# A change to a kernel

A Trainium2 kernel in raw Bass. Each change is traced through the code before it is run; then its result is given, and at the end why.

## The inputs

From the reference program:

~~~python
D_MODEL = 1024
BATCH = 1
SEQ = 512
DEPTH = 1
D_POOL = D_MODEL // 2
POOL_WINDOWS = (2, 4, 8, 16)
N_POOL_GROUPS = len(POOL_WINDOWS)
POOL_GROUP_DIM = D_POOL // N_POOL_GROUPS
V_HEAD_DIM = 64
N_HEADS = (D_MODEL // 2) // V_HEAD_DIM
D_ATTN = N_HEADS * V_HEAD_DIM
D_MIX = D_POOL + D_ATTN
QK_NOPE_DIM = 64
QK_ROPE_DIM = 32
QK_DIM = QK_NOPE_DIM + QK_ROPE_DIM
Q_LORA_RANK = D_MODEL // 4
KV_LORA_RANK = D_MODEL // 8
ROPE_THETA = 10000.0
Q_BLOCK = 128
D_IN_PROJ = D_POOL + Q_LORA_RANK + KV_LORA_RANK + QK_ROPE_DIM
N_EXPERTS = 32
TOP_K = 4
D_EXPERT = D_MODEL
SWIGLU_ALPHA = 1.702
SWIGLU_LIMIT = 7.0
MOE_BLOCK = 128
RMS_EPS = 1e-6
H_A = 4
DK_A = 128
DV_A = 128
W_A = H_A * DV_A
CONV_W = 4
CHUNK = 64
H_B = 4
R_KV = 128
DV_B = 128
W_B = H_B * DV_B
H_IDX = 8
D_IDX = 64
TOPK_MAX = 256
N_BUCKETS = 32
MAX_EXACT = 16
MAX_DIST = 128
EPS = 1e-6
SPLITS = (3 * W_A, W_A, H_A, H_A, H_B * R_KV, R_KV, W_B, H_IDX * D_IDX, D_IDX, H_IDX)
D_IN = 3792
def setup_inputs(seed=0):
    out = dict(first_inputs(seed))
    for name, value in second_inputs(seed + 1).items():
        if name != "x":
            out[name + "_2"] = value
    return out
def setup_inputs(seed=0):
    import zlib
    import numpy as np
    out = dict(_drawn_inputs(seed))
    spreads = {}
    factors = {'b_gate_up': 8.0,
     'b_down': 8.0,
     'b_ada_2': 4.433,
     'g_gdn_2': 14.35,
     'g_kv_2': 8.0,
     'rel_bias_2': 2.917,
     'g_post_2': 3.882}
    for name, (base, spread) in spreads.items():
        noise = np.random.default_rng([zlib.crc32(name.encode()), seed]).standard_normal(out[name].shape)
        drawn = base * np.exp(spread * noise) if base else spread * noise
        out[name] = __import__('jax').numpy.asarray(drawn.astype(out[name].dtype))
    for name, factor in factors.items():
        out[name] = (out[name] * factor).astype(out[name].dtype)
    return out
~~~

## The kernel

This version passes the check below. Parts that the changes do not touch are left out, as marked.

~~~python
import math
from contextlib import ExitStack
import numpy as np
import concourse.bass as bass
from concourse import mybir
P = 128
F32, BF16, F16 = mybir.dt.float32, mybir.dt.bfloat16, mybir.dt.float16
F32R = mybir.dt.float32r
I32, U32 = mybir.dt.int32, mybir.dt.uint32
ALU = mybir.AluOpType
ACT = mybir.ActivationFunctionType
AX = mybir.AxisListType.X
S, D = 512, 1024
T, KT = S // P, D // P
EPS = 1e-6
# ... lines 16 to 20 left out
D_IN1 = D_POOL + QLAT + KVLAT + ROPE
# ... lines 22 to 29 stand in the diff
D_IN2 = 3792
# ... lines 31 to 34 left out
VEC = {}
# ... lines 36 to 63 left out
    half = ROPE // 2
# ... lines 65 to 85 left out
class Place:
    def __init__(self, base, at, end):
        self.base, self.at, self.end = base, at, end
    def align(self):
        self.at += -self.at % 8
        return self.at
    def take(self, *shape, dt=F32, parts=P):
        n = int(np.prod(shape))
        words = n if dt not in (BF16, F16) else (n + 1) // 2
        assert self.at + words <= self.end, (self.at, words, self.end)
        ap = self.base[0:parts, self.at:self.at + words]
        self.at += words
        if dt != F32:
            ap = ap.bitcast(dt)
        if len(shape) == 2:
            ap = ap.rearrange("p (a b) -> p a b", a=shape[0])
        if len(shape) == 3:
            ap = ap.rearrange("p (a b c) -> p a b c", a=shape[0], b=shape[1])
        return ap
RING = CHUNKS * 2048
REST = 28632
PARTS_AT = REST - 2 * (PARTS - EARLY) * 2048
def build(nc, a, out):
    with ExitStack() as ctx:
        sems, stages = {}, []
        def sig(name):
            if name not in sems:
                sems[name] = nc.alloc_semaphore(f"{name}_{len(stages)}")
            return sems[name]
        def retire(kept=""):
# ... lines 116 to 119 left out
        ring = ctx.enter_context(nc.sbuf_tensor("ring", [P, RING], F32))
        rest = ctx.enter_context(nc.sbuf_tensor("rest", [P, REST], F32))
# ... lines 122 to 128 left out
        hi = parts[0:EARLY] + parts[2 * EARLY:EARLY + PARTS]
        lo = parts[EARLY:2 * EARLY] + parts[EARLY + PARTS:]
# ... lines 131 to 136 stand in the diff
        m["mod_scale"] = keep.take(KT)
        m["mod_shift"] = keep.take(KT)
# ... lines 139 to 148 left out
        m["first_free"] = keep.at
        m["gateT"] = keep.take(T, P, parts=E)
# ... lines 151 to 157 stand in the diff
        first_block(nc, a, m)
        retire(("chunk_loaded", "rows_loaded"))
# ... lines 160 to 164 left out
def con(m, name, n, parts=P):
    return m["con"][0:parts, CON[name]:CON[name] + n]
def col(m, name, n=0, parts=P):
    at = VEC[name] + n
    return m["vecT"][0:parts, at:at + 1]
class Chain:
    def __init__(self, eng, sem):
        self.eng, self.sem, self.n = eng, sem, 0
    def link(self, ins):
        self.n += 1
        ins.then_inc(self.sem, 1)
        self.eng.wait_ge(self.sem, self.n)
def newton(nc, chain, y, v, tmp):
    chain.link(nc.vector.scalar_tensor_tensor(out=tmp, in0=v, scalar=-0.5, in1=y, op0=ALU.mult, op1=ALU.mult))
    chain.link(nc.vector.tensor_tensor(tmp, tmp, y, ALU.mult))
    return nc.vector.scalar_tensor_tensor(out=y, in0=tmp, scalar=1.5, in1=y, op0=ALU.add, op1=ALU.mult)
def first_block(nc, a, m):
    sig, bank, ring, rest, x = m["sig"], m["bank"], m["ring"], m["rest"], m["x"]
    keep = Place(rest, m["first_free"], REST)
    ident, ones = con(m, "ident", P), con(m, "ones", P)
# ... lines 185 to 187 left out
    xn = head.take(T, D)
    hT = head.take(KT, S)
# ... lines 190 to 226 left out
    ss, ssv, ssi, sst = (small[:, 4 * n:4 * n + 4] for n in range(4))
# ... lines 228 to 232 left out
    half = small[:, 156:157]
# ... lines 234 to 238 left out
    list_hot, xg = f["hot"], f["xg"]
    room = Place(rest, m["room"][0], m["room"][1])
    gateT, b_down = m["gateT"], m["b_down"]
    logits, picked, ranks, total = (room.take(T, E) for _ in range(4))
    hot, hot2 = (room.take(T * TOPK, E) for _ in range(2))
# ... lines 244 to 253 stand in the diff
    POOL_TURNS = [2 + 5 * g for g in range(GROUPS)]
# ... lines 255 to 261 left out
    with nc.Block() as block:
        @block.sync
        def _(sp):
# ... lines 265 to 267 left out
            rows = [("g_attn", a["g_attn_norm"].rearrange("l (r q) -> (l r) q", q=P)),
# ... lines 269 to 364 left out
                chain.link(nc.gpsimd.tensor_copy(pick[r, :], con(m, "ident", P)[r, 32 * q:32 * q + 32]))
# ... lines 366 to 680 left out
        def _(dve):
# ... lines 682 to 699 left out
                V.tensor_scalar(xn[:, t, :], x[:, t, :], ssi[:, t:t + 1], None, ALU.mult).then_inc(sig("xn_ready"), 1)
# ... lines 701 to 849 left out
            V.tensor_tensor(m["gates"], best[:, :, 0:TOPK], spread(best[:, :, 0], TOPK), ALU.subtract).then_inc(sig("best_ready"), 1)
            chain.link(V.tensor_copy(place_k.rearrange("p (t k) -> p t k", t=T), place_i[:, :, 0:TOPK]))
            chain.link(V.tensor_tensor(hot, repeat(con(m, "iota", E), T * TOPK), spread(place_k, E), ALU.is_equal))
# ... lines 853 to 859 left out
            chain.link(V.tensor_scalar(m["slot"][:, :, 0:E], logits, -1.0, None, ALU.add))
            for t in range(T):
                ins = V.tensor_scalar(list_hot[:, t, :], con(m, "iota", P), m["slot"][:, t, 0:1], None, ALU.is_equal)
# ... lines 863 to 867 left out
            chain.link(V.tensor_reduce(gsum, m["gates"], AX, ALU.add))
            chain.link(V.reciprocal(ginv, gsum))
            chain.link(V.tensor_tensor(m["gates"], m["gates"], spread(ginv, TOPK), ALU.mult))
            chain.link(V.tensor_tensor(hot2, hot, spread(m["gates"].rearrange("p t k -> p (t k)"), E), ALU.mult))
            V.tensor_reduce(total, hot2.rearrange("p (t k) e -> p t e k", t=T), AX, ALU.add).then_inc(sig("gate_by_expert"), 1)
            chain.link(V.tensor_scalar(extra, count, float(P), None, ALU.is_gt))
            chain.link(V.scalar_tensor_tensor(out=extra, in0=count, scalar=2.0 * P, in1=extra, op0=ALU.is_gt, op1=ALU.add))
# ... lines 875 to 883 stand in the diff
            chain.link(V.tensor_tensor(m["mod_shift"], bank[2][:, 0:8], m["vecT"][:, VEC["b_ada"]:VEC["b_ada"] + 8], ALU.add))
            chain.link(V.tensor_tensor(m["mod_scale"], bank[2][:, 8:16], m["vecT"][:, VEC["b_ada"] + 8:VEC["b_ada"] + 16], ALU.add))
            chain.link(V.scalar_tensor_tensor(out=m["mod_scale"], in0=m["mod_scale"], scalar=1.0, in1=m["vecT"][:, VEC["g_pre"]:VEC["g_pre"] + 8], op0=ALU.add, op1=ALU.mult))
# ... lines 887 to 896 left out
def repeat(ap, n):
    return ap.unsqueeze(1).broadcast_to([ap.shape[0], n] + list(ap.shape[1:]))
# ... lines 899 to 905 left out
def load_extra_chunk(sp, a, m, e, c):
    dst = m["ring"][0:P, c * 2048:(c + 1) * 2048]
    if c < 8:
        half, k = c // 4, 2 * (c % 4)
# ... lines 910 to 919 left out
def halve_to(nc, chain, out, ap):
    n = ap.shape[2]
    while n > 2:
        n //= 2
        chain.link(nc.gpsimd.tensor_tensor(ap[:, :, 0:n], ap[:, :, 0:n], ap[:, :, n:2 * n], ALU.add))
# ... lines 925 to 941 stand in the diff
    chain.link(P_.tensor_tensor(le, repeat(upto, MAX_EXTRA), spread(con(m, "iota16", MAX_EXTRA), E), ALU.subtract))
    chain.link(P_.tensor_scalar(le, le, 0.0, None, ALU.is_le))
# ... lines 944 to 947 left out
    chain.link(P_.tensor_tensor(le, le, repeat(r["extra"], MAX_EXTRA), ALU.mult))
    halve_to(nc, chain, bj, le)
    chain.link(P_.tensor_tensor(bj, con(m, "iota16", MAX_EXTRA), bj, ALU.subtract))
    chain.link(P_.tensor_scalar(m["extra"][:, 0:MAX_EXTRA], bj, 1.0, float(P), ALU.add, ALU.mult))
    return P_.tensor_copy(m["extra_i"][:, MAX_EXTRA:MAX_EXTRA + 1], upto[:, E - 1:E])
def expert_places(m, keep):
    f = {}
# ... lines 955 to 961 stand in the diff
# ... lines 962 to 969 left out
    keep.at = m["late_end"]
    m["b_gu"] = keep.take(2 * DE, dt=BF16)
    m["b_gu_end"] = keep.at
# ... lines 973 to 978 stand in the diff
    f = m["f"]
    ident, iota = con(m, "ident", P), con(m, "iota", P)
    b_gu, pick = m["b_gu"], m["pick"]
    hot, xg, xT_hi, xT_lo, sigm, up, act_, actT_hi, actT_lo, y = (
# ... lines 983 to 990 left out
    def wait_used(eng, i, c):
        eng.wait_ge(sig("chunk_used"), CHUNKS * i + c + 1)
    def flat(ap, h):
        return ap[:, 4 * h:4 * h + 4, :].rearrange("p k n -> p (k n)")
    with nc.Block() as block:
        @block.sync
        def _(sp):
            sp.dma_start(m["b_down"], a["b_down"][0]).then_inc(sig("b_down_loaded"), 16)
            sp.sem_inc(sig("y_stored"), 16)
            def store_rows(e):
                sp.wait_ge(sig("y_ready"), e + 3)
                sp.dma_start(m["y_dram"][bass.ts(e, P), :], y).then_inc(sig("y_stored"), 16)
# ... lines 1003 to 1021 left out
# ... lines 1022 to 1038 stand in the diff
                gather_rows(pool, m, f).then_inc(sig("rows_loaded"), 16)
            gather(1)
            store_routes(nc, m, chain)
            store_extra_blocks(nc, m, chain).then_inc(sig("routes_stored"), 1)
            with pool.Fori(1, E) as e:
                pool.wait_ge(sig("index_ready"), e + 2)
                pool.wait_ge(sig("rows_turned"), e + 1)
# ... lines 1046 to 1051 stand in the diff
            act.sem_inc(sig("hi_ready"), EARLY)
# ... lines 1053 to 1069 left out
            def copy_y(i):
                wait_used(act, i, CHUNKS - 1)
                act.wait_ge(sig("y_stored"), 16 * i)
                nc.scalar.activation(y[:, 0:512], bank[6][:], ACT.Copy)
                nc.scalar.activation(y[:, 512:D], bank[7][:], ACT.Copy).then_inc(sig("y_ready"), 1)
# ... lines 1075 to 1109 left out
            for c in (8, 9, 10):
# ... lines 1111 to 1121 stand in the diff
                for t in range(T):
                    ins = nc.tensor.matmul(bank[6][:, 0:1], hot[:, t, :], f["token"][:, t:t + 1], start=(t == 0), stop=(t == T - 1))
                ins.then_inc(sig("index_done"), 1)
            def turn_rows(n):
                pe.wait_ge(sig("rows_loaded"), 16 * n)
# ... lines 1127 to 1191 left out
                    down(i, c)
# ... lines 1193 to 1211 stand in the diff
            V = nc.vector
            dve.sem_inc(sig("lo_ready"), EARLY)
            dve.sem_inc(sig("hot_ready"), 1)
            dve.sem_inc(sig("index_ready"), 1)
            def make_lo(i, c, counts=1):
                dve.wait_ge(sig("hi_ready"), CHUNKS * i + c + 1)
                V.tensor_tensor(lo[c % PARTS], raw(c), hi[c % PARTS].bitcast(F32), ALU.subtract).then_inc(sig("lo_ready"), counts)
            def list_of(e):
                for t in range(T):
                    ins = V.tensor_scalar(hot[:, t, :], iota, m["slot"][:, t, bass.ds(e, 1)], None, ALU.is_equal)
# ... lines 1222 to 1280 left out
            for c in (6, 7):
# ... lines 1282 to 1287 stand in the diff
            for c in (8, 9, 10):
                make_lo(E, c)
# ... lines 1290 to 1298 stand in the diff
def extra_blocks(eng, m):
    return eng.value_load(m["extra_i"][0:1, MAX_EXTRA:MAX_EXTRA + 1], min_val=0, max_val=MAX_EXTRA)
def extra_experts(nc, a, m):
# ... lines 1302 to 1307 stand in the diff
        @block.sync
        def _(sp):
            n = extra_blocks(sp, m)
# ... lines 1311 to 1320 stand in the diff
                    for c in range(CHUNKS):
                        load_extra_chunk(sp, a, m, e, c)
                sp.wait_ge(sig("X_down_done"), n + 1)
# ... lines 1324 to 1327 left out
        def _(pool):
            n = extra_blocks(pool, m)
            with pool.If(n > 0):
                with pool.Fori(0, n) as j:
# ... lines 1332 to 1337 stand in the diff
            act.sem_inc(sig("X_y_ready"), 1)
            with act.If(n > 0):
                with act.Fori(0, n) as j:
                    for h in range(2):
                        act.wait_ge(sig(f"X_rows_turned{h}"), j + 1)
                        nc.scalar.activation(xT[:, 4 * h:4 * h + 4, :].rearrange("p k n -> p (k n)"), bank[4 + h][:], ACT.Copy).then_inc(sig(f"X_xT_ready{h}"), 1)
                    for h in range(2):
                        act.wait_ge(sig(f"X_gate_ready{h}"), j + 1)
                        nc.scalar.activation(sigm[:, h, :], gate[:, h, :], ACT.Sigmoid, scale=ALPHA).then_inc(sig(f"X_sigm_ready{h}"), 1)
# ... lines 1347 to 1368 stand in the diff
                    pe.wait_ge(sig("X_rows_loaded"), 16 * j + 16)
# ... lines 1370 to 1392 left out
                    for c in range(4):
# ... lines 1394 to 1397 left out
                        for k in range(2):
                            for q in range(2):
# ... lines 1400 to 1409 stand in the diff
                    for t in range(T):
                        ins = V.tensor_scalar(hot[:, t, :], iota, m["extra"][:, bass.ds(j, 1)], m["slot"][:, t, bass.ds(e, 1)], ALU.add, ALU.is_equal)
# ... lines 1412 to 1414 left out
                    for h in range(2):
                        dve.wait_ge(sig(f"X_gate_up_done{h}"), j + 1)
# ... lines 1417 to 1420 left out
                        V.tensor_tensor(up[:, h, :], up[:, h, :], gate[:, h, :], ALU.mult).then_inc(sig(f"X_gated{h}"), 1)
# ... lines 1422 to 1427 stand in the diff
    strict, negmask = con(m, "strict", P), con(m, "negmask", P)
# ... lines 1429 to 1432 left out
    state = LT[:, 0].rearrange("p h n -> p (h n)").rearrange("p (h n) -> p h n", h=HA)
# ... lines 1434 to 1441 stand in the diff
    back = Place(ring, 4 * 4096, RING)
# ... lines 1443 to 1446 left out
    diff, decay_row = step_L, cross
# ... lines 1448 to 1465 stand in the diff
    bias = keep.take(HB, S)
# ... lines 1467 to 1472 left out
    ss, ssv, ssi, sst, ss2 = (keep.take(T) for _ in range(5))
    best = keep.take(8)
    half = keep.take(1)
# ... lines 1476 to 1479 left out
    bias_sum, logits, probs = relu, taps[:, :, 0:S], square
# ... lines 1481 to 1486 left out
    def delta_chunk(i, step):
        t, at = divmod(i - 4, 3)
        return t if at == step and 0 <= t < T else None
# ... lines 1490 to 1497 stand in the diff
            sp.dma_start(g_kv, a["g_kv_2"].partition_broadcast(P)).then_inc(sig("g_kv_loaded"), 16)
            sp.dma_start(a_log, a["a_log_2"].partition_broadcast(P)).then_inc(sig("decay_loaded"), 16)
            sp.dma_start(dt_bias, a["dt_bias_2"].partition_broadcast(P)).then_inc(sig("decay_loaded"), 16)
            for n in range(2, len(GROUPS2)):
                if n >= 3:
# ... lines 1503 to 1509 stand in the diff
                    sp.dma_start(m["bias_dram"], bias_row).then_inc(sig("bias_stored"), 16)
                    sp.wait_ge(sig("bias_stored"), 16)
                    for h in range(HB):
                        src = bass.AP(m["bias_dram"].tensor, h * (S + P), [[1, P], [1, S]])
                        sp.dma_start(bias[:, h, :], src).then_inc(sig("bias_loaded"), 16)
# ... lines 1515 to 1530 left out
# ... lines 1531 to 1556 stand in the diff
# ... lines 1557 to 1589 left out
        def _(act):
            chain = Chain(act, sig("D_scalar_own"))
            A = nc.scalar
            def rsqrt(k, y, v):
                act.wait_ge(sig("var_ready"), k + 1)
# ... lines 1595 to 1615 stand in the diff
# ... lines 1616 to 1620 left out
            A.sem_inc(sig("small_ready"), 1)
# ... lines 1622 to 1626 left out
            for i in range(3 * HI):
# ... lines 1628 to 1632 left out
# ... lines 1633 to 1640 stand in the diff
            act.wait_ge(sig("decay_loaded"), 32)
            A.activation(a_log, a_log, ACT.Exp).then_inc(sig("a_exp"), 1)
            A.activation(s2, s2, ACT.Exp, scale=-1.0).then_inc(sig("ab_exp"), 1)
# ... lines 1644 to 1724 left out
            for h in range(HA):
                act.wait_ge(sig("o_logs"), h + 1)
                A.activation(flat(o_inv, h), flat(o_inv, h), ACT.Exp, scale=-0.5).then_inc(sig("rsqrt_ready"), 1)
            for t in range(T):
                for c in range(2):
                    act.wait_ge(sig("mix_done"), 2 * t + c + 1)
                    A.activation(square[:, c, :], bank[2 * (t % 2) + c][:], ACT.Square, accum_out=(ss, ss2)[c][:, t:t + 1]).then_inc(sig("mix_squared"), 1)
                    act.wait_ge(sig("mix_squared"), 2 * t + c + 1)
# ... lines 1733 to 1752 stand in the diff
# ... lines 1753 to 1949 left out
        def _(dve):
            chain = Chain(dve, sig("D_vector_own"))
            V = nc.vector
            def variance(v, s, scale):
                V.tensor_scalar(v, s, scale, EPS, ALU.mult, ALU.add).then_inc(sig("var_ready"), 1)
            def root(k, y, v, t):
# ... lines 1956 to 1980 stand in the diff
# ... lines 1981 to 2177 left out
    sig, bank = m["sig"], m["bank"]
# ... lines 2179 to 2184 left out
        turned = ident if n == 0 else inverseT[:, t, h, :]
        if n < 6:
            nc.tensor.matmul(bank[2 + i % 2][:, o], turned, cross[:, i % 2, h, :], start=True, stop=True, skip_group_check=True)
        ins = nc.tensor.matmul(bank[4 + i % 2][:, o], cross[:, i % 2, h, :], turned, start=True, stop=True, skip_group_check=True)
# ... lines 2189 to 2208 left out
~~~

## The check

Each version is built for the chip and then run in the instruction-level simulator with its race detector on. The run must end, and the outputs must be finite and agree with the reference within bounds. A version can fail by a data race, a semaphore race, a deadlock, NaN or inf, wrong values, a read of memory that it has not written, or a refusal by the build. The simulator fills memory that was never written with NaN and refuses most reads of bytes that still belong to an earlier tile.

## Change 1, to the kernel above

~~~diff
--- before.py
+++ after.py
@@ -22,8 +22,8 @@
 E, TOPK, DE = 32, 4, 1024
 ALPHA, LIMIT = 1.702, 7.0
 MAX_EXTRA = 16
-BLOCKS = E + MAX_EXTRA
 CHUNKS = 12
+SUM_BANKS = (1, 2, 3, 0, 4, 5, 6, 7)
 RAW, PARTS = 4, 6
 EARLY = 4
 HA, HB, HI, DI = 4, 4, 8, 64
@@ -131,6 +131,9 @@
         bank = [ctx.enter_context(nc.psum_tensor(f"bank{n}", [P, 512], F32)) for n in range(8)]
         keep = Place(rest, 0, REST)
         m = {"hi": hi, "lo": lo, "ring": ring, "rest": rest, "rounded": rounded, "bank": bank, "sig": sig}
+        m["results"] = [ring[:, at + n * D:at + (n + 1) * D] for at in (RAW * 2048, (RAW + EARLY) * 2048) for n in range(4)]
+        m["hT"] = ring[:, 12288:16384].rearrange("p (k n) -> p k n", k=KT)
+        m["xg"] = ring[:, 20480:24576].rearrange("p (t d) -> p t d", t=T)
         m["x"] = keep.take(T, D)
         m["con"] = keep.take(NCON)
         m["vecT"] = keep.take(P)
@@ -151,7 +154,7 @@
         m["b_down"] = keep.take(D, parts=E)
         m["free"] = keep.at
         m["h2_dram"] = nc.dram_tensor("h2_rows", [S, D], F32, kind="Internal").ap()
-        m["y_dram"] = nc.dram_tensor("expert_rows", [BLOCKS * P, D], F32, kind="Internal").ap()
+        m["y_dram"] = nc.dram_tensor("expert_rows", [E * P, D], F32, kind="Internal").ap()
         m["bias_dram"] = nc.dram_tensor("bias_by_distance", [HB, S + P], F32, kind="Internal").ap()
         m["late_end"] = m["first_free"] + 9 * D
         m["f"] = expert_places(m, Place(rest, m["free"], PARTS_AT))
@@ -244,10 +247,10 @@
     best, place_k = room.take(T, 8), room.take(T * TOPK)
     place_i = room.take(T, 8, dt=U32)
     picked_b = room.take(T, E, dt=BF16)
-    count, extra, upto, base1, one_e = (room.take(E) for _ in range(5))
+    count, extra, upto, one_e = (room.take(E) for _ in range(4))
     gsum, ginv = room.take(T), room.take(T)
     ej, bj = room.take(MAX_EXTRA), room.take(MAX_EXTRA)
-    m["routes"] = {"hot": hot, "hot2": hot2, "ranks": ranks, "work": logits, "base1": base1, "upto": upto,
+    m["routes"] = {"hot": hot, "hot2": hot2, "ranks": ranks, "work": logits, "total": total, "upto": upto,
                    "extra": extra, "place_k": place_k, "ej": ej, "bj": bj}
     SCALE = QK ** -0.5
     N_ATT = T * H1
@@ -875,9 +878,6 @@
             chain.link(V.scalar_tensor_tensor(out=extra, in0=count, scalar=3.0 * P, in1=extra, op0=ALU.is_gt, op1=ALU.add))
             chain.link(V.memset(one_e, 1.0))
             chain.link(V.tensor_tensor_scan(upto, one_e, extra, 0.0, ALU.mult, ALU.add))
-            chain.link(V.tensor_tensor(base1, upto, extra, ALU.subtract))
-            chain.link(V.tensor_scalar(base1, base1, float(P), float(P * (E - 1)), ALU.mult, ALU.add))
-            chain.link(V.tensor_tensor(base1, base1, con(m, "base0", E), ALU.subtract))
             first_lo(2)
             first_lo(3)
             dve.wait_ge(sig("mod_summed"), 1)
@@ -925,17 +925,24 @@
     chain.link(nc.gpsimd.tensor_tensor(out, ap[:, :, 0], ap[:, :, 1], ALU.add))
 def store_routes(nc, m, chain):
     P_, r = nc.gpsimd, m["routes"]
-    work, ranks, hot, hot2, upto = r["work"], r["ranks"], r["hot"], r["hot2"], r["upto"]
-    chain.link(P_.tensor_scalar(work, ranks, float(P), None, ALU.is_ge))
-    chain.link(P_.tensor_tensor(work, work, repeat(r["base1"], T), ALU.mult))
-    chain.link(P_.tensor_tensor(work, work, ranks, ALU.add))
-    chain.link(P_.tensor_tensor(work, work, repeat(con(m, "base0", E), T), ALU.add))
+    work, ranks, hot, hot2, place_k = r["work"], r["ranks"], r["hot"], r["hot2"], r["place_k"]
+    gates = m["gates"].rearrange("p t k -> p (t k)")
+    chain.link(P_.tensor_copy(m["f"]["total"], r["total"]))
+    chain.link(P_.tensor_scalar(work, ranks, float(P - 1), None, ALU.is_le))
+    chain.link(P_.memset(work[:, :, E - 1], 0.0))
+    chain.link(P_.tensor_tensor(ranks, ranks, repeat(con(m, "base0", E), T), ALU.add))
+    chain.link(P_.tensor_scalar(ranks, ranks, 1.0, None, ALU.add))
+    chain.link(P_.tensor_tensor(work, work, ranks, ALU.mult))
     for k in range(TOPK):
         hk = hot.rearrange("p (t k) e -> p t k e", t=T)[:, :, k, :]
         h2k = hot2.rearrange("p (t k) e -> p t k e", t=T)[:, :, k, :]
         chain.link(P_.tensor_tensor(h2k, hk, work, ALU.mult))
-    halve_to(nc, chain, r["place_k"], hot2)
-    chain.link(P_.tensor_copy(m["dest"].rearrange("p t k -> p (t k)"), r["place_k"]))
+    halve_to(nc, chain, place_k, hot2)
+    kept = hot2[:, 0, 0:T * TOPK]
+    chain.link(P_.tensor_scalar(kept, place_k, 1.0, None, ALU.is_ge))
+    chain.link(P_.tensor_tensor(gates, gates, kept, ALU.mult))
+    chain.link(P_.tensor_scalar(place_k, place_k, 1.0, 0.0, ALU.subtract, ALU.max))
+    chain.link(P_.tensor_copy(m["dest"].rearrange("p t k -> p (t k)"), place_k))
 def store_extra_blocks(nc, m, chain):
     P_, r = nc.gpsimd, m["routes"]
     le, sums, upto, ej, bj = r["hot2"][:, 0:MAX_EXTRA, :], r["hot"][:, 0:MAX_EXTRA, :], r["upto"], r["ej"], r["bj"]
@@ -955,7 +962,7 @@
     def pair(name):
         at = keep.align()
         f[name] = keep.take(KT, P)
-        keep.take(KT, P)
+        f[name + "_second"] = keep.take(KT, P)
         for n, part in enumerate(("_hi", "_lo")):
             f[name + part] = m["rounded"](name + part, "rest", at + n * D, D).rearrange("p (k n) -> p k n", k=KT)
     pair("xT")
@@ -973,6 +980,13 @@
     pair("actT")
     f["y"] = keep.take(D)
     f["spare"] = keep.take(1)
+    f["total"] = keep.take(T, E)
+    m["square_x"], m["square_xg"], m["scale_at"], m["scale_xn"], m["scale_x"], m["var_x"] = (keep.take(T) for _ in range(6))
+    m["half"] = keep.take(1)
+    f["hot_gate"] = f["xg"][:, 0:T * P].rearrange("p (t n) -> p t n", t=T)
+    f["hot_gateT"] = f["xT"][:, 0:4, :]
+    f["g_final"] = f["xT_second"].rearrange("p k n -> p (k n)")
+    f["xn"] = m["rest"][:, m["room"][0]:m["room"][0] + 4 * D].rearrange("p (t d) -> p t d", t=T)
     return f
 def experts(nc, a, m):
     sig, bank, ring = m["sig"], m["bank"], m["ring"]
@@ -1022,17 +1036,20 @@
             for c in range(8, CHUNKS):
                 wait_lo(sp, E - 1, c)
                 load_chunk(sp, a, m, E - 1, c, c % RAW)
+            wait_used(sp, E - 1, 7)
+            sp.dma_start(f["g_final"], a["g_final"].rearrange("(o n) -> o n", o=1).partition_broadcast(P)).then_inc(sig("g_final_loaded"), 16)
             store_rows(E - 2)
+            for t in range(T):
+                sp.wait_ge(sig(f"results_loaded{t}"), 16 * TOPK)
             for n in range(2):
                 for c in (8 + 2 * n, 9 + 2 * n):
                     wait_lo(sp, E, c)
                 load_columns(sp, a, m, n).then_inc(sig(f"slot_loaded{n}"), 16)
-            store_rows(E - 1)
-            sp.wait_ge(sig("y_stored"), 16 * (E + 1))
-            sp.wait_ge(sig("b_down_loaded"), 16)
+            sp.wait_ge(sig("y_stored"), 16 * E)
         @block.gpsimd
         def _(pool):
             chain = Chain(pool, sig("B_pool_own"))
+            chain.link(nc.gpsimd.memset(m["half"], -0.5))
             def gather(e):
                 pool.wait_ge(sig("index_ready"), e + 1)
                 pool.wait_ge(sig("rows_turned"), e)
@@ -1046,6 +1063,15 @@
                 pool.sem_inc(sig("gather_begins"), 1)
                 gather_rows(pool, m, f).then_inc(sig("rows_loaded"), 16)
             pool.wait_ge(sig("rows_loaded"), 16 * (E + 1))
+            wait_used(pool, E - 1, 7)
+            pool.wait_ge(sig("y_stored"), 16 * E)
+            for n in range(T * TOPK):
+                t, k = n // TOPK, n % TOPK
+                if n >= 8:
+                    pool.wait_ge(sig("combined"), n - 7)
+                pool.indirect_dma_start(out=m["results"][n % 8], out_offset=None, in_=m["y_dram"],
+                                        in_offset=bass.IndirectOffsetOnAxis(ap=m["dest"][:, t, k:k + 1].bitcast(U32), axis=0)).then_inc(sig(f"results_loaded{t}"), 16)
+            finish_pool(nc, pool, m, chain, "")
         @block.scalar
         def _(act):
             act.sem_inc(sig("y_ready"), 2)
@@ -1111,11 +1137,17 @@
                 make_hi(E, c, E, (i, c))
             act.wait_ge(sig("act_turned0"), E)
             nc.scalar.activation(flat(actT_hi, 0), bank[4][:], ACT.Copy).then_inc(sig("actT_hi0"), 1)
+            copy_y(i)
             make_hi(E, 11, E, (i, 11))
             act.wait_ge(sig("act_turned1"), E)
             nc.scalar.activation(flat(actT_hi, 1), bank[5][:], ACT.Copy).then_inc(sig("actT_hi1"), 1)
-            copy_y(i)
+            act.wait_ge(sig("last_hot_turned"), 1)
+            nc.scalar.activation(f["hot_gateT"].rearrange("p t n -> p (t n)"), bank[0][:], ACT.Copy).then_inc(sig("last_hotT"), 1)
             copy_y(E)
+            for t in range(T):
+                act.wait_ge(sig("x_summed"), 2 * t + 2)
+                finish_act(nc, act, m, "", t)
+            finish_act(nc, act, m, "", T)
         @block.tensor
         def _(pe):
             def list_rows():
@@ -1193,19 +1225,48 @@
             i = E - 1
             for h in range(2):
                 pe.wait_ge(sig(f"act_ready{h}"), i)
-            pe.wait_ge(sig("y_ready"), i + 1)
             gate_ups(i, i, more=False)
             wait_actT(i)
+            pe.wait_ge(sig("y_ready"), i + 1)
             for c in (8, 9, 10):
                 down(i, c)
             turn_act(0, E)
             down(i, 11, counts=1 + 8)
             turn_act(1, E)
+            pe.wait_ge(sig("last_hot"), 1)
+            for t in range(T):
+                ins = nc.tensor.transpose(bank[0][:, t * P:(t + 1) * P], f["hot_gate"][:, t, :], ident)
+            ins.then_inc(sig("last_hot_turned"), 1)
             pe.wait_ge(sig("y_ready"), E + 1)
             for c in range(8, CHUNKS):
                 if c in (8, 10):
                     pe.wait_ge(sig(f"actT_lo{(c - 8) // 2}"), E)
                 down(E, c)
+            def expert_bias(n):
+                if n == 0:
+                    pe.wait_ge(sig("b_down_loaded"), 16)
+                if n == 3:
+                    pe.wait_ge(sig("last_hotT"), 1)
+                if n == 6:
+                    pe.wait_ge(sig("y_ready"), E + 2)
+                if n == 4:
+                    for h in range(2):
+                        pe.wait_ge(sig(f"actT_lo{h}"), E)
+                nc.tensor.matmul(bank[SUM_BANKS[n]][:], m["gateT"][:, n // 2, :], m["b_down"][:, (n % 2) * 512:(n % 2 + 1) * 512], start=True, stop=False, skip_group_check=True)
+            def last_rows(n):
+                pe.wait_ge(sig("last_hotT"), 1)
+                pe.wait_ge(sig("y_ready"), E + 2)
+                nc.tensor.matmul(bank[SUM_BANKS[n]][:], f["hot_gateT"][:, n // 2, :], y[:, (n % 2) * 512:(n % 2 + 1) * 512], start=False, stop=True, skip_group_check=True).then_inc(sig("last_summed"), 1)
+            expert_bias(0)
+            expert_bias(1)
+            for n in range(2 * T):
+                last_rows(n)
+                if n + 2 < 2 * T:
+                    expert_bias(n + 2)
+                if n == 5:
+                    finish_pe(nc, pe, m, "", 0)
+            for t in range(1, T):
+                finish_pe(nc, pe, m, "", t)
         @block.vector
         def _(dve):
             chain = Chain(dve, sig("B_vector_own"))
@@ -1282,6 +1343,11 @@
                 make_lo(i, c)
             act_lo(0, i)
             act_lo(1, i)
+            dve.wait_ge(sig("routes_stored"), 1)
+            dve.wait_ge(sig("rows_turned"), E)
+            for t in range(T):
+                ins = V.tensor_scalar(f["hot_gate"][:, t, :], iota, m["slot"][:, t, E - 1:E], f["total"][:, t, E - 1:E], ALU.is_equal, ALU.mult)
+            ins.then_inc(sig("last_hot"), 1)
             for c in (8, 9, 10, 11):
                 make_lo(i, c, counts=1 if c < 11 else 1 + 8)
             activate(i)
@@ -1290,9 +1356,86 @@
             act_lo(0, E)
             make_lo(E, 11)
             act_lo(1, E)
+            x = m["x"]
+            dve.wait_ge(sig("routes_stored"), 1)
+            for t in range(T):
+                for k in range(TOPK):
+                    n = t * TOPK + k
+                    dve.wait_ge(sig(f"results_loaded{t}"), 16 * TOPK)
+                    if k:
+                        dve.wait_ge(sig("combined"), n)
+                    V.scalar_tensor_tensor(out=x[:, t, :], in0=m["results"][n % 8], scalar=m["gates"][:, t, k:k + 1], in1=x[:, t, :], op0=ALU.mult, op1=ALU.add).then_inc(sig("combined"), 1)
+                if t:
+                    finish_dve(nc, dve, m, chain, "", t - 1)
+                dve.wait_ge(sig("combined"), TOPK * (t + 1))
+                for c in range(2):
+                    n = 2 * t + c
+                    dve.wait_ge(sig("last_summed"), n + 1)
+                    o = x[:, t, c * 512:(c + 1) * 512]
+                    V.tensor_tensor(o, bank[SUM_BANKS[n]][:], o, ALU.add).then_inc(sig("x_summed"), 1)
+                dve.wait_ge(sig("x_summed"), 2 * t + 2)
+                if t == 0:
+                    dve.wait_ge(sig("g_final_loaded"), 16)
+                final_gain(nc, m, t).then_inc(sig("xg_ready"), 1)
+            finish_dve(nc, dve, m, chain, "", T - 1)
 def gather_rows(pool, m, f):
     return pool.indirect_dma_start(out=f["xg"], out_offset=None, in_=m["h2_dram"],
                                    in_offset=bass.IndirectOffsetOnAxis(ap=f["index"].bitcast(U32), axis=0))
+def final_gain(nc, m, t):
+    return nc.vector.tensor_tensor(m["xg"][:, t, :], m["x"][:, t, :], m["f"]["g_final"], ALU.mult)
+def finish_dve(nc, dve, m, chain, pre, t):
+    sig, V, c = m["sig"], nc.vector, slice(t, t + 1)
+    dve.wait_ge(sig(pre + "squares"), 2 * t + 2)
+    chain.link(V.scalar_tensor_tensor(out=m["scale_at"][:, c], in0=m["square_x"][:, c], scalar=EPS, in1=m["square_xg"][:, c], op0=ALU.mult, op1=ALU.add))
+    V.tensor_scalar(m["scale_at"][:, c], m["scale_at"][:, c], 1.0 / D, EPS * EPS, ALU.mult, ALU.add).then_inc(sig(pre + "scale_at"), 1)
+    if t == T - 1:
+        dve.wait_ge(sig(pre + "scale_xn"), T)
+        V.tensor_scalar(m["f"]["xn"][:, t, :], m["xg"][:, t, :], m["scale_xn"][:, c], None, ALU.mult).then_inc(sig(pre + "xn_last"), 1)
+        dve.wait_ge(sig(pre + "hT_turned"), 2 * T)
+        for k in range(4, KT):
+            o = slice((k - 4) * P, (k - 3) * P)
+            V.tensor_scalar(m["hT"][:, k, t * P:(t + 1) * P], m["bank"][SUM_BANKS[2 * t + 1]][:, o], m["mod_scale"][:, k:k + 1], m["mod_shift"][:, k:k + 1], ALU.mult, ALU.add)
+def finish_pool(nc, pool, m, chain, pre):
+    sig = m["sig"]
+    for t in range(T):
+        c = slice(t, t + 1)
+        pool.wait_ge(sig(pre + "scale_at"), t + 1)
+        nc.gpsimd.tensor_tensor(m["scale_xn"][:, c], m["scale_at"][:, c], m["half"], ALU.pow).then_inc(sig(pre + "scale_xn"), 1)
+    pool.wait_ge(sig(pre + "squares"), 2 * T)
+    chain.link(nc.gpsimd.tensor_scalar(m["var_x"], m["square_x"], 1.0 / D, EPS, ALU.mult, ALU.add))
+    chain.link(nc.gpsimd.tensor_tensor(m["scale_x"], m["var_x"], m["half"].broadcast_to([P, T]), ALU.pow))
+def finish_act(nc, act, m, pre, t):
+    sig, A, xn = m["sig"], nc.scalar, m["f"]["xn"]
+    def turned(t, halves):
+        for h in range(halves):
+            act.wait_ge(sig(pre + "hT_turned"), 2 * t + h + 1)
+            for k in range(4 * h, 4 * h + 4):
+                o = slice((k % 4) * P, (k % 4 + 1) * P)
+                A.activation(m["hT"][:, k, t * P:(t + 1) * P], m["bank"][SUM_BANKS[2 * t + h]][:, o], ACT.Identity, bias=m["mod_shift"][:, k:k + 1], scale=m["mod_scale"][:, k:k + 1])
+    if t < T:
+        c = slice(t, t + 1)
+        A.activation(xn[:, t, :], m["x"][:, t, :], ACT.Square, accum_out=m["square_x"][:, c]).then_inc(sig(pre + "squares"), 1)
+        act.wait_ge(sig(pre + "squares"), 2 * t + 1)
+        act.wait_ge(sig(pre + "xg_ready"), t + 1)
+        A.activation(xn[:, t, :], m["xg"][:, t, :], ACT.Square, accum_out=m["square_xg"][:, c]).then_inc(sig(pre + "squares"), 1)
+    if 1 <= t < T:
+        act.wait_ge(sig(pre + "scale_xn"), t)
+        act.wait_ge(sig(pre + "squares"), 2 * t)
+        A.activation(xn[:, t - 1, :], m["xg"][:, t - 1, :], ACT.Copy, scale=m["scale_xn"][:, t - 1:t]).then_inc(sig(pre + "xn_ready"), 1)
+    if 2 <= t <= T:
+        turned(t - 2, 2)
+    if t == T:
+        turned(T - 1, 1)
+def finish_pe(nc, pe, m, pre, t):
+    sig, xn = m["sig"], m["f"]["xn"]
+    if t < T - 1:
+        pe.wait_ge(sig(pre + "xn_ready"), t + 1)
+    else:
+        pe.wait_ge(sig(pre + "xn_last"), 1)
+    for h in range(2):
+        for k in range(4 * h, 4 * h + 4):
+            ins = nc.tensor.transpose(m["bank"][SUM_BANKS[2 * t + h]][:, (k % 4) * P:(k % 4 + 1) * P], xn[:, t, k * P:(k + 1) * P], con(m, "ident", P))
+        ins.then_inc(sig(pre + "hT_turned"), 1)
 def load_columns(sp, a, m, n):
     dst = m["ring"][:, (n % 3) * 4096:(n % 3 + 1) * 4096].rearrange("p (k n) -> p k n", k=KT)
     return sp.dma_start(dst, a["w_in_2"][0, :, GROUPS2[n]:GROUPS2[n] + 512].rearrange("(k p) n -> p k n", p=P))
@@ -1302,6 +1445,7 @@
     sig, bank, ring, f = m["sig"], m["bank"], m["ring"], m["f"]
     ident, iota = con(m, "ident", P), con(m, "iota", P)
     hot, xg, xT, gate, sigm, up, act_, actT, y = (f[n] for n in ("hot", "xg", "xT", "gate", "sigm", "up", "act", "actT", "y"))
+    hot_gate, hot_gateT, x = f["hot_gate"], f["hot_gateT"], m["x"]
     def expert(eng, j):
         return eng.value_load(m["extra_i"][0:1, bass.ds(j, 1)], min_val=0, max_val=E - 1)
     with nc.Block() as block:
@@ -1311,10 +1455,6 @@
             with sp.If(n > 0):
                 for q in range(2):
                     sp.wait_ge(sig(f"slot_loaded{q}"), 16)
-                for b in range(MAX_EXTRA):
-                    sp.dma_start(m["y_dram"][(E + b) * P:(E + b + 1) * P, :], y).then_inc(sig("X_filled"), 16)
-                sp.wait_ge(sig("X_filled"), 16 * MAX_EXTRA)
-                sp.sem_inc(sig("X_fill_done"), 1)
                 with sp.Fori(0, n) as j:
                     sp.wait_ge(sig("X_down_done"), j + 1)
                     e = expert(sp, j)
@@ -1332,6 +1472,7 @@
                     pool.wait_ge(sig("X_index_ready"), j + 1)
                     pool.sem_inc(sig("X_gather_begins"), 1)
                     gather_rows(pool, m, f).then_inc(sig("X_rows_loaded"), 16)
+                finish_pool(nc, pool, m, Chain(pool, sig("X_pool_own")), "X_")
         @block.scalar
         def _(act):
             n = extra_blocks(act, m)
@@ -1347,22 +1488,26 @@
                     for h in range(2):
                         act.wait_ge(sig(f"X_act_turned{h}"), j + 1)
                         nc.scalar.activation(actT[:, 4 * h:4 * h + 4, :].rearrange("p k n -> p (k n)"), bank[4 + h][:], ACT.Copy).then_inc(sig(f"X_actT_ready{h}"), 1)
-                    act.wait_ge(sig("X_fill_done"), 1)
                     act.wait_ge(sig("X_down_done"), j + 2)
+                    act.wait_ge(sig("X_rows_summed"), j + 1)
                     nc.scalar.activation(y[:, 0:512], bank[6][:], ACT.Copy)
                     nc.scalar.activation(y[:, 512:D], bank[7][:], ACT.Copy).then_inc(sig("X_y_ready"), 1)
-                    act.wait_ge(sig("X_y_ready"), j + 2)
-                    act.dma_start(m["y_dram"][bass.ds((j + E) * P, P), :], y).then_inc(sig("X_y_stored"), 16)
-                    act.wait_ge(sig("X_y_stored"), 16 * j + 16)
+                    act.wait_ge(sig("X_hot_turned"), j + 1)
+                    nc.scalar.activation(hot_gateT.rearrange("p t n -> p (t n)"), bank[4][:], ACT.Copy).then_inc(sig("X_hotT_ready"), 1)
+                act.wait_ge(sig("X_x_summed"), n + 1)
+                for t in range(T + 1):
+                    finish_act(nc, act, m, "X_", t)
         @block.tensor
         def _(pe):
             n = extra_blocks(pe, m)
             pe.sem_inc(sig("X_down_done"), 1)
+            pe.sem_inc(sig("X_rows_summed"), 1)
             with pe.If(n > 0):
                 with pe.Fori(0, n) as j:
                     e = expert(pe, j)
                     pe.wait_ge(sig("X_hot_ready"), j + 1)
                     pe.wait_ge(sig("X_y_ready"), j + 1)
+                    pe.wait_ge(sig("X_x_summed"), j + 1)
                     for t in range(T):
                         ins = nc.tensor.matmul(bank[6][:, 0:1], hot[:, t, :], f["token"][:, t:t + 1], start=(t == 0), stop=(t == T - 1))
                     ins.then_inc(sig("X_index_done"), 1)
@@ -1400,10 +1545,22 @@
                                 ins = nc.tensor.matmul(bank[6 + q][:], actT[:, 2 * c + k, :], w[:, k, q * 512:(q + 1) * 512],
                                                        start=(c == 0 and k == 0), stop=(c == 3 and k == 1), skip_group_check=True)
                     ins.then_inc(sig("X_down_done"), 1)
+                    pe.wait_ge(sig("X_hot_gate"), j + 1)
+                    for t in range(T):
+                        ins = nc.tensor.transpose(bank[4][:, t * P:(t + 1) * P], hot_gate[:, t, :], ident)
+                    ins.then_inc(sig("X_hot_turned"), 1)
+                    pe.wait_ge(sig("X_y_ready"), j + 2)
+                    pe.wait_ge(sig("X_hotT_ready"), j + 1)
+                    for q in range(2 * T):
+                        ins = nc.tensor.matmul(bank[q][:], hot_gateT[:, q // 2, :], y[:, (q % 2) * 512:(q % 2 + 1) * 512], start=True, stop=True)
+                    ins.then_inc(sig("X_rows_summed"), 1)
+                for t in range(T):
+                    finish_pe(nc, pe, m, "X_", t)
         @block.vector
         def _(dve):
             V = nc.vector
             n = extra_blocks(dve, m)
+            dve.sem_inc(sig("X_x_summed"), 1)
             with dve.If(n > 0):
                 with dve.Fori(0, n) as j:
                     e = expert(dve, j)
@@ -1422,6 +1579,24 @@
                         dve.wait_ge(sig(f"X_gated{h}"), j + 1)
                         dve.wait_ge(sig(f"X_sigm_ready{h}"), j + 1)
                         V.tensor_tensor(act_[:, h, :], up[:, h, :], sigm[:, h, :], ALU.mult).then_inc(sig(f"X_act_ready{h}"), 1)
+                    dve.wait_ge(sig("X_rows_turned1"), j + 1)
+                    for t in range(T):
+                        ins = V.tensor_scalar(hot_gate[:, t, :], hot[:, t, :], f["total"][:, t, bass.ds(e, 1)], None, ALU.mult)
+                    ins.then_inc(sig("X_hot_gate"), 1)
+                    dve.wait_ge(sig("X_rows_summed"), j + 2)
+                    for q in range(2 * T):
+                        o = x[:, q // 2, (q % 2) * 512:(q % 2 + 1) * 512]
+                        ins = V.tensor_tensor(o, bank[q][:], o, ALU.add)
+                    ins.then_inc(sig("X_x_summed"), 1)
+                chain = Chain(dve, sig("X_vector_own"))
+                dve.wait_ge(sig("X_x_summed"), n + 1)
+                for q in range(2):
+                    dve.wait_ge(sig(f"X_gate_up_done{q}"), n)
+                dve.wait_ge(sig("X_down_done"), n + 1)
+                for t in range(T):
+                    final_gain(nc, m, t).then_inc(sig("X_xg_ready"), 1)
+                for t in range(T):
+                    finish_dve(nc, dve, m, chain, "X_", t)
 def second_block(nc, a, m, out):
     sig, bank, ring, rest, x = m["sig"], m["bank"], m["ring"], m["rest"], m["x"]
     ident, ones, upper = con(m, "ident", P), con(m, "ones", P), con(m, "upper", P)
@@ -1434,8 +1609,7 @@
     v_new = LT[:, 1]
     o_square, o_var, o_inv, o_tmp = kg, qgT, u_sb, wT
     mid = Place(ring, 3 * 4096, 4 * 4096)
-    hT = mid.take(KT, S)
-    mid = Place(ring, 3 * 4096, 4 * 4096)
+    hT = m["hT"]
     inverse, inverseT = mid.take(T, HA, P), mid.take(T, HA, P)
     mid = Place(ring, 3 * 4096, 4 * 4096)
     mixT = mid.take(KT, S)
@@ -1448,18 +1622,16 @@
     back = Place(ring, 4 * 4096, RING)
     w_out = back.take(KT, D)
     keep = Place(rest, m["first_free"], REST)
-    rows = [ring[:, 3 * 4096 + n * D:3 * 4096 + (n + 1) * D] for n in range(12)] + [keep.take(D) for _ in range(4)]
+    keep.take(4 * D)
     w_small = keep.take(KT, 208)
     tables = Place(rest, keep.at - KT * 208, keep.at)
     levels, w_uv = tables.take(8, P), tables.take(HB, P)
     z_a, z_b = keep.take(HA, S), keep.take(HB, S)
-    xn = rest[:, keep.at - 4096:keep.at].rearrange("p (t d) -> p t d", t=T)
     over_rows = Place(rest, m["first_free"], m["first_free"] + 4 * D)
     q_bT, oT = over_rows.take(HB, S), over_rows.take(HA, S)
     ikT, ckvT, ckv = keep.take(S), keep.take(S), keep.take(T, P)
     score = [None] + [keep.take((t + 1) * P) for t in range(1, T)]
     relu = keep.take(2, S)
-    g_final = rest[:, keep.at - D:keep.at]
     taps = keep.take(2, S + 4)
     square = keep.take(2, S)
     var, inv, tmp = keep.take(S), keep.take(S), keep.take(S)
@@ -1490,8 +1662,6 @@
     with nc.Block() as block:
         @block.sync
         def _(sp):
-            sp.dma_start(g_final, a["g_final"].rearrange("(o n) -> o n", o=1).partition_broadcast(P)).then_inc(sig("g_final_loaded"), 16)
-            sp.wait_ge(sig("combined"), 3 * TOPK)
             sp.dma_start(w_small[:, :, 0:72], a["w_in_2"][0, :, 3720:3792].rearrange("(k p) n -> p k n", p=P)).then_inc(sig("w_small_loaded"), 16)
             sp.dma_start(w_small[:, :, 72:80], a["w_in_2"][0, :, 2048:2056].rearrange("(k p) n -> p k n", p=P)).then_inc(sig("w_small_loaded"), 16)
             sp.dma_start(w_small[:, :, 80:208], a["w_in_2"][0, :, 2568:2696].rearrange("(k p) n -> p k n", p=P)).then_inc(sig("w_small_loaded"), 16)
@@ -1503,7 +1673,6 @@
                     sp.wait_ge(sig("tile_done"), 4 * (n - 2) + (1 if n > 3 else 0))
                 load_columns(sp, a, m, n).then_inc(sig(f"slot_loaded{n % 3}"), 16)
                 if n == 2:
-                    sp.wait_ge(sig("combined"), 16)
                     sp.dma_start(bucket_rows, a["buckets"]).then_inc(sig("buckets_loaded"), 16)
                     sp.dma_start(rel_bias, a["rel_bias_2"]).then_inc(sig("buckets_loaded"), 16)
                     sp.wait_ge(sig("bias_row_ready"), 1)
@@ -1531,26 +1700,9 @@
         @block.gpsimd
         def _(pool):
             chain = Chain(pool, sig("D_pool_own"))
-            def gather_results(results):
-                for n in range(T * TOPK):
-                    t, k = n // TOPK, n % TOPK
-                    if n == 12:
-                        pool.wait_ge(sig("expert_bias_done"), 2 * T)
-                    pool.indirect_dma_start(out=rows[n], out_offset=None, in_=results,
-                                            in_offset=bass.IndirectOffsetOnAxis(ap=m["dest"][:, t, k:k + 1].bitcast(U32), axis=0)).then_inc(sig(f"rows_loaded{t}"), 16)
-            with pool.If(extra_blocks(pool, m) > 0):
-                gather_results(m["y_dram"])
-            with pool.Else():
-                gather_results(m["y_dram"][0:E * P, :])
             pool.wait_ge(sig("half_ready"), 1)
             def root_of(v, y):
                 return nc.gpsimd.tensor_tensor(y, v, half.broadcast_to([P, v.shape[1]]), ALU.pow)
-            for i in range(2):
-                for t in range(T):
-                    c = slice(t, t + 1)
-                    pool.wait_ge(sig(f"squares{i}"), t + 1)
-                    chain.link(nc.gpsimd.tensor_scalar(ssv[:, c], (ss, ss2)[i][:, c], 1.0 / D, EPS, ALU.mult, ALU.add))
-                    root_of(ssv[:, c], (ssi, sst)[i][:, c]).then_inc(sig(f"root{i}"), 1)
             pool.wait_ge(sig("var_ready"), 1)
             root_of(ssv, ssi).then_inc(sig("ckv_root"), 1)
             nc.gpsimd.memset(taps[:, 0, 0:3], 0.0)
@@ -1595,21 +1747,15 @@
                 chain.link(A.activation(y, v, ACT.Ln))
                 A.activation(y, y, ACT.Exp, scale=-0.5).then_inc(sig("rsqrt_ready"), 1)
             for t in range(T):
-                act.wait_ge(sig("combined"), TOPK * (t + 1))
-                chain.link(A.activation(xn[:, t, :], x[:, t, :], ACT.Square, accum_out=ss[:, t:t + 1]))
-                A.sem_inc(sig("squares0"), 1)
-            for t in range(T):
-                act.wait_ge(sig("x_normed"), t + 1)
-                chain.link(A.activation(xn[:, t, :], x[:, t, :], ACT.Square, accum_out=ss2[:, t:t + 1]))
-                A.sem_inc(sig("squares1"), 1)
-            for k in range(KT):
-                act.wait_ge(sig("hT_turned"), k + 1)
-                A.activation(hT[:, k, :], bank[k % 2][:], ACT.Identity, bias=m["mod_shift"][:, k:k + 1], scale=m["mod_scale"][:, k:k + 1]).then_inc(sig("hT_ready"), 1)
+                ins = A.activation(x[:, t, :], m["xg"][:, t, :], ACT.Copy, scale=m["scale_x"][:, t:t + 1])
+            ins.then_inc(sig("x_normed"), 1)
             act.wait_ge(sig("bias_row_done"), 1)
             A.activation(bias_row[:, 0:S], bank[7][0:HB, :], ACT.Copy)
             A.activation(bias_row[:, S:S + P], bank[6][0:HB, 0:P], ACT.Copy).then_inc(sig("bias_row_ready"), 1)
             for n in range(5):
                 act.wait_ge(sig("tile_done"), n + 1)
+                if n == 0:
+                    act.wait_ge(sig("x_normed"), 1)
                 if n < 4:
                     A.activation(iqT[:, n, :], bank[n % 2][:], ACT.Copy).then_inc(sig("tile_read"), 1)
                 else:
@@ -1633,8 +1779,6 @@
                 act.wait_ge(sig("index_done"), i + 1)
                 if i >= 2:
                     act.wait_ge(sig("relu_read"), i - 1)
-                if i == 0:
-                    act.wait_ge(sig("x_normed"), T)
                 A.activation(relu[:, i % 2, 0:n], bank[2 + i % 2][:, 0:n], ACT.Relu).then_inc(sig("relu_ready"), 1)
             act.wait_ge(sig("ab_ready"), 1)
             A.activation(beta, small[:, :, 8:12], ACT.Exp, scale=-1.0).then_inc(sig("b_exp"), 1)
@@ -1733,20 +1877,9 @@
         @block.tensor
         def _(pe):
             M = nc.tensor
-            for n in range(2 * T):
-                M.matmul(bank[n][:], m["gateT"][:, n // 2, :], m["b_down"][:, (n % 2) * 512:(n % 2 + 1) * 512], start=True, stop=True).then_inc(sig("expert_bias_done"), 1)
-            for k in range(KT):
-                if k >= 2:
-                    pe.wait_ge(sig("hT_ready"), k - 1)
-                for t in range(T):
-                    if k == 0:
-                        pe.wait_ge(sig("xn_ready"), t + 1)
-                    ins = M.transpose(bank[k % 2][:, t * P:(t + 1) * P], xn[:, t, k * P:(k + 1) * P], ident)
-                ins.then_inc(sig("hT_turned"), 1)
             pe.wait_ge(sig("buckets_loaded"), 32)
             M.matmul(bank[7][0:HB, :], rel_bias, bucket_rows[:, 0:S], start=True, stop=True)
             M.matmul(bank[6][0:HB, 0:P], rel_bias, bucket_rows[:, S:S + P], start=True, stop=True).then_inc(sig("bias_row_done"), 1)
-            pe.wait_ge(sig("hT_ready"), KT)
             def tile(i, w, c0, n):
                 if i >= 2:
                     pe.wait_ge(sig("tile_read"), i - 1)
@@ -1956,25 +2089,6 @@
                 dve.wait_ge(sig("rsqrt_ready"), k + 1)
                 chain.link(newton(nc, chain, y, v, t))
             V.memset(half, -0.5).then_inc(sig("half_ready"), 1)
-            for n in range(2 * T):
-                o = x[:, n // 2, (n % 2) * 512:(n % 2 + 1) * 512]
-                dve.wait_ge(sig("expert_bias_done"), n + 1)
-                V.tensor_tensor(o, bank[n][:], o, ALU.add).then_inc(sig("expert_bias_added"), 1)
-            for t in range(T):
-                dve.wait_ge(sig("expert_bias_added"), 2 * t + 2)
-                dve.wait_ge(sig(f"rows_loaded{t}"), 16 * TOPK)
-                for k in range(TOPK):
-                    n = t * TOPK + k
-                    if k:
-                        dve.wait_ge(sig("combined"), n)
-                    V.scalar_tensor_tensor(out=x[:, t, :], in0=rows[n], scalar=m["gates"][:, t, k:k + 1], in1=x[:, t, :], op0=ALU.mult, op1=ALU.add).then_inc(sig("combined"), 1)
-            dve.wait_ge(sig("g_final_loaded"), 16)
-            for t in range(T):
-                dve.wait_ge(sig("root0"), t + 1)
-                V.scalar_tensor_tensor(out=x[:, t, :], in0=x[:, t, :], scalar=ssi[:, t:t + 1], in1=g_final, op0=ALU.mult, op1=ALU.mult).then_inc(sig("x_normed"), 1)
-            for t in range(T):
-                dve.wait_ge(sig("root1"), t + 1)
-                V.tensor_scalar(xn[:, t, :], x[:, t, :], sst[:, t:t + 1], None, ALU.mult).then_inc(sig("xn_ready"), 1)
             dve.wait_ge(sig("ckv_squares"), 1)
             variance(ssv, ss, 1.0 / P)
             dve.wait_ge(sig("small_ready"), 1)
~~~

### Trace

1. Hunks in order.
 - Constants: `BLOCKS` goes and `SUM_BANKS` is added.
 - `build`: `results`, `hT` and `xg` become views of `ring`; `y_dram` shrinks to E*P rows.
 - Router: `base1` goes and `total` is passed on.
 - `store_routes`: gates are masked and `dest` clamped.
 - `expert_places`: small tiles are added, plus aliases `hot_gate` over `f["xg"]`, `hot_gateT` over `xT`, `g_final` over the second half of `xT`, and `xn` over `room`.
 - `experts`: result gathers, a scatter of expert E-1 by matmul, the combine and the normalisation tail, with new semaphores.
 - `extra_experts`: the same tail with prefix `X_`, and `x` summed directly.
 - `second_block`: the combine, norms and transposes go; one `x` scaling on ACT remains.

2. Ring views. RAW*2048 = 8192 and (RAW+EARLY)*2048 = 16384. `results` cover 8192..12287 and 16384..20479, `hT` 12288..16383, and `xg` 20480..24575, where RING = 24576. With `c % PARTS`, chunks 8, 9, 10, 11 use parts 2, 3, 4, 5, so taking the early hi and lo parts in order from 8192 and 16384, `results` lie over parts 0 and 1. Could gathers overwrite weights still in use? `wait_used(pool, E - 1, 7)` waits for 12*31+8 = 380, after the last gate chunk. The `xg` view lies over lo parts 2 and 3, and `final_gain` follows `last_summed`, which PE issues after `down(E, c)`. Closed.

3. y counts. `y_ready` starts at 2, and copy_y(1) makes 3, which `store_rows(0)` awaits. copy_y(31) makes 33 and `store_rows(30)` waits for 33. `y_stored` starts at 16, and 31 stores bring it to 512 = 16*E, which SP, Pool and copy_y(32) all await. copy_y(32) makes 34 = E+2, awaited by `last_rows`. Closed.

4. Result gathers. n=0..7 fill eight slots; n=8 waits `combined` 1, n=11 waits 4, n=15 waits 8. DVE at t=2 needs n=8..11, hence `combined` 4, which t=0 gave. At t=3 it needs `combined` 8, given by t=1. Each `results_loaded{t}` receives 4*16 = 64 and is awaited only at 64, the full total, as the Trainium skill's DMA page requires. No cycle.

5. Routes. For expert E-1 or rank ≥ P, `work` is 0, so the pick is 0, `kept` is 0 and the gate becomes 0; `dest` is max(-1, 0) = 0. Row 0 of `y_dram` has been stored, so the product is finite. For a kept route place+1 ≥ 1, minus 1 gives the place. DVE reads the masked gates after `routes_stored`. Does anything still need `base1` or rows past E*P? The writers of both are removed with them. Closed.

6. Bias and sum banks. Order n=0..7 is banks 1, 2, 3, 0, 4, 5, 6, 7. Bank 0 holds the transposed hot gates; `expert_bias(3)` waits `last_hotT`. Banks 4 and 5 wait `actT_lo`, banks 6 and 7 wait `y_ready` E+2. Each bias matmul has `start=True` in its own bank and its `last_rows(n)` adds later with `start=False`; no other group opens there between. The PSUM page's zero-region rule is kept.

7. Finish order. At n=5 PE issues expert_bias(7), then waits `xn_ready` 1. That needs ACT at t=1 (`x_summed` 4), and `last_summed` 4 is already issued. It also needs `scale_xn` 1 from Pool, which has left its gathers after `combined` 8. DVE gives `scale_at` 1 after the t=1 combine, and that needs `squares` 2. Then last_rows(6) and (7) proceed. At t=3 DVE reads bank 7 and ACT reads bank 6. No deadlock and no bank conflict here.

8. `g_final` lands on `xT_second`, the words of `xT_lo`. The wait for chunk 7 of E-1 ends the last gate/up reading. `hot_gateT` lies on the first 512 words of `xT`; ACT writes it after `last_hot_turned`, behind the same matmuls. Closed.

9. `hot_gate` is `f["xg"][:, 0:T * P]`, the tile each expert's gather fills: `indirect_dma_start(out=f["xg"], ...)`. DVE now does:
 `dve.wait_ge(sig("routes_stored"), 1)`, `dve.wait_ge(sig("rows_turned"), E)`, then four writes of 128 columns into words 0..511. Are all gathers into this tile finished by then?
 Pool: `gather(1)` waits `index_ready` 2 and `rows_turned` 1. In `pool.Fori(1, E)`, trip e=1 waits 3 and 2, a middle trip e=16 waits 18 and 17, and the last, e=31, waits `index_ready` 33 and `rows_turned` 32. Each trip then calls `gather_rows`.
 Count: `rows_loaded` is kept by `retire(("chunk_loaded", "rows_loaded"))`, so it enters carrying one gather (16). gather(1) makes 32 and 31 trips make 528. Pool's own wait is `16 * (E + 1)` = 528. There are thus 33 gathers for 32 experts; the 33rd is a surplus one past the last expert.

10. That 33rd gather is issued once `rows_turned` reaches 32. DVE's write is released by the same value, 32. `routes_stored` is incremented before the Pool loop and says nothing about this gather. The turned-rows signal covers PE's reading of rows 31, not the DMA writing after it.

11. Could another path order the two? Pool waits 528 after its loop, but its next signals are `results_loaded` and `combined`, which DVE reaches only after its `last_hot` writes. `gather_begins` is incremented before the DMA and carries no completion. PE's `turn_rows(n)` waits `16 * n`, and a turn of the 33rd gather is not needed by gate_ups(31, 31, `more=False`). The hunk's DVE neighbours, `act_lo(0, i)` and `act_lo(1, i)`, concern expert 30's activations. Bodies of some helpers are left out; no printed wait there covers 528. Per the DMA page only the full completion increment says the data has landed, and none is awaited by DVE.

12. Consequence: the DMA writes all 1024 words of `f["xg"]` while DVE writes, and PE then transposes, words 0..511. These are unordered write/write and write/read pairs. In time the gather would probably end first, since DVE is most of an expert behind, so the values may even be right; the missing order remains.

13. Extra path for contrast. `hot_gate` there follows `X_rows_turned1` j+1, and the next gather for j+1 needs a new index from PE, which waits `X_x_summed` j+1. After trip j `X_x_summed` is j+2. No surplus gather exists there. `X_rows_summed` starts at 1, trip j makes j+2, and DVE awaits j+2. Closed.

14. Second block. ACT writes `x` from `m["xg"]` and `scale_x`, and `relu_ready` work follows on the same queue; the first tile read also waits `x_normed`. `hT` is the same range as the old `mid.take`. Nothing is found in the printed part.

15. Weighing. Counts, banks, values and ring reuse hold. The one unclosed access is DVE's write of `hot_gate` against the 33rd gather, both released by `rows_turned` = 32. The race detector is expected to report it; left-out helper lines are the remaining doubt.

Verdict before the run: it fails with a data race (chance of passing: 27 in 100).

### Result

The version failed with a data race.

~~~text
RaceCondition: Single-core race (core 0)
WRITE(rest) without proper synchronization with prior op WRITE(rest) that updates rows_loaded_0 to 528, but this WRITE only waited on rows_loaded_0 >= 512. The prior op is SDMA packets on SWDGE queue 0 (qPoolDynamic) engines 0,1,2,3,4,5,6,7,8,9,10,11,12,13,14,15 (#32 on engine 0).
Prior Instruction I-2227 :  PL DMACopy out=[dt.float32@rest_set+10539:[[28632, 128], [1, 1024]]] in=[dt.float32@h2_rows_set:[[1024, 512], [1, 1024]], dt.uint32@rest_set+10538:[[28632, 128], [1, 1]], R[Pool_last_index_2225]] queue=qPoolDynamic mode=Copy oob_is_err=True cce_op=AluOpType.bypass single_packet=False ant_dge_precooked=False  update:S[rows_loaded_0]+=16
Current Instruction I-3448 : DVE TensorScalarPtr wait:S[rows_turned_1]>=32 out=[dt.float32@rest_set+10539:[[28632, 128], [1, 128]]] in=[dt.float32@rest_set+4736:[[28632, 128], [1, 128]], dt.float32@rest_set+6438:[[28632, 128], [1, 1]], dt.float32@rest_set+20024:[[28632, 128], [1, 1]]] op0=AluOpType.is_equal reverse0=False op1=AluOpType.mult reverse1=False apply_transpose=False is_tensor_scalar_addr=False is_scalar_tensor_tensor=False is_tensor_tensor_scan=False negate_second_output=False 
~~~

## Trying a fix

Steps 9 to 11 found it: the prior write is the 33rd gather, which raises `rows_loaded_0` to 528. DVE's `hot_gate` write at `rest` word 10539 waits for `rows_turned_1` 32, which covers only `rows_loaded_0` 512. It must itself wait for 528.

~~~diff
--- before.py
+++ after.py
@@ -1346,4 +1346,5 @@
             dve.wait_ge(sig("routes_stored"), 1)
             dve.wait_ge(sig("rows_turned"), E)
+            dve.wait_ge(sig("rows_loaded"), 16 * (E + 1))
             for t in range(T):
                 ins = V.tensor_scalar(f["hot_gate"][:, t, :], iota, m["slot"][:, t, E - 1:E], f["total"][:, t, E - 1:E], ALU.is_equal, ALU.mult)
~~~

The full count 528 puts the last gather's writes before all four `hot_gate` writes, and before PE's transposes through `last_hot`. No later increment of this semaphore is printed. The gather needs `rows_turned` 32 and `index_ready` 33; the latter is likely given earlier by DVE in left-out lines, so a deadlock is unlikely. The main risk is a second fault in the long new tail, hidden by this early race. Chance of passing: 77 in 100.

The patched version passed the check.

The pass confirms that the wait removes the reported race and deadlocks nothing in the simulator; it was not run on a chip. It cures the fault, giving up overlap of DVE's later work with the last gather. "It must itself wait for 528" is too narrow: an increment by Pool after its own wait for 528, awaited by DVE, would order the write too. The forecast's `index_ready` order was a guess at left-out lines.

## Why change 1 failed

The deciding rule is in the Trainium skill's DMA page: only the full completion increment means the data has landed. The passing kernel had no `hot_gate` write, and Pool waited for the last gather before the block ended.

A chip is exposed too, since a late gather would overwrite the one-hot gates before PE transposes them.

The trace in hindsight. The verdict before the run was right. Steps 9 to 11 decided it.

Step 11 is false in "its next signals are `results_loaded` and `combined`": Pool only waits on `combined`, which DVE increments. Pool's gathers signal `results_loaded`.

Step 13 is false in "the next gather for j+1 needs a new index from PE, which waits `X_x_summed` j+1": in trip j+1 PE waits for j+2. The order still holds.

Step 12's timing, "DVE is most of an expert behind", is a guess that no run shows. Steps 2 and 9 rested partly on left-out code for the part layout and `retire`; the name `rows_loaded_0` supports that the semaphore was kept. The patched version's pass shows no second fault in the paths that the check ran.

To carry over. When a change puts a new tile over a DMA gather's destination, count every gather issued, a surplus last one included. Check that every access to the new tile is ordered after the full completion count of each such gather, or ends before that gather is issued. An order after the reader of the previous gather is not enough.
